# A change to a kernel

A Trainium2 kernel in raw Bass. Each change is traced through the code before it is run; then its result is given, and at the end why.

## The inputs

From the reference program:

~~~python
D_MODEL = 1024
BATCH = 1
SEQ = 512
DEPTH = 1
GLA_HEADS = 4
GLA_DK_HEAD = 64
GLA_DV_HEAD = 128
GLA_DK = GLA_HEADS * GLA_DK_HEAD
GLA_DV = GLA_HEADS * GLA_DV_HEAD
GLA_GATE_RANK = 16
GLA_GATE_TAU = 16.0
GLA_CHUNK = 64
SWA_Q_HEADS = 8
SWA_KV_HEADS = 2
SWA_HEAD_DIM = 64
SWA_WINDOW = 128
SWA_BLOCK = 128
SWA_Q_DIM = SWA_Q_HEADS * SWA_HEAD_DIM
SWA_KV_DIM = SWA_KV_HEADS * SWA_HEAD_DIM
POOL_GROUPS = 4
POOL_GROUP_DIM = 128
POOL_DIM = POOL_GROUPS * POOL_GROUP_DIM
POOL_WINDOWS = (2, 4, 8, 16)
N_BRANCHES = 3
D_FF = 2816
CONV_WIDTH = 3
RMS_EPS = 1e-6
SPLIT_SIZES = (GLA_DK, GLA_DK, GLA_DV, GLA_GATE_RANK, GLA_DV,
               SWA_Q_DIM, SWA_KV_DIM, SWA_KV_DIM,
               POOL_DIM,
               N_BRANCHES * D_MODEL)
N_IN = sum(SPLIT_SIZES)
SPLIT_POINTS = tuple(int(v) for v in np.cumsum(SPLIT_SIZES)[:-1])
DEPTH_2 = 2
CHUNK = 64
QBLOCK = 128
N_A = DEPTH_2 // 2
N_B = DEPTH_2 - N_A
FOX_HEADS = 16
FOX_HEAD_DIM = 64
MLA_HEADS = 16
CONV_W = 3
def setup_inputs(seed=0):
    out = dict(first_inputs(seed))
    for name, value in second_inputs(seed + 1).items():
        if name != "x":
            out[name + "_2"] = value
    return out
def setup_inputs(seed=0):
    import zlib
    import numpy as np
    out = dict(_drawn_inputs(seed))
    spreads = {}
    factors = {'gla_b_gate': 2.723,
     'swa_sinks': 6.131,
     'ffn_conv_b': 6.574,
     'fox_norm_2': 8.0,
     'kv_in_norm_2': 8.0,
     'kv_norm_2': 8.0,
     'mla_norm_2': 8.0,
     'q_norm_2': 8.0,
     'ffn_norm_2': 7.84,
     'ffn_conv_b_2': 8.0,
     'final_norm_2': 2.839}
    for name, (base, spread) in spreads.items():
        noise = np.random.default_rng([zlib.crc32(name.encode()), seed]).standard_normal(out[name].shape)
        drawn = base * np.exp(spread * noise) if base else spread * noise
        out[name] = __import__('jax').numpy.asarray(drawn.astype(out[name].dtype))
    for name, factor in factors.items():
        out[name] = (out[name] * factor).astype(out[name].dtype)
    return out
~~~

## The kernel

This version passes the check below. Parts that the changes do not touch are left out, as marked.

~~~python
from contextlib import ExitStack
import numpy as np
import concourse.bass as bass
from concourse import mybir
ALU = mybir.AluOpType
ACT = mybir.ActivationFunctionType
AX = mybir.AxisListType
F32 = mybir.dt.float32
F32R = mybir.dt.float32r
BF16 = mybir.dt.bfloat16
U8 = mybir.dt.uint8
P = 128
T = 512
NT = T // P
D = 1024
KD = D // P
# ... lines 17 to 21 left out
SLOT = BLOCKS * P
RING = 4
# ... lines 24 to 35 left out
    first = [("g", POOL, 0), ("g", POOL, 1), ("y", POOL, 0), ("y", POOL, 1), ("g", POOL, 2), ("g", POOL, 3),
             ("y", POOL, 2), ("g", POOL, 4), ("g", POOL, 5), ("y", POOL, 3), ("y", POOL, 4), ("g", POOL, 6),
             ("y", POOL, 5), ("y", POOL, 6), ("g", POOL, 7), ("g", SWA, 0), ("y", POOL, 7),
             ("g", SWA, 1), ("g", SWA, 2), ("g", SWA, 3), ("g", SWA, 4)]
# ... lines 40 to 51 left out
ROWS = ((1, 384, 128), (2, 0, 256), (1, 0, 384), (0, 0, 512))
# ... lines 53 to 56 left out
COLS = ((0, 0, 512), (1, 0, 384), (2, 0, 256), (1, 384, 128))
IN_HEAD = ("low", "sk", "k0", "k1")
# ... lines 59 to 65 left out
        col, out = 0, []
        for group, matrix, first, blocks in parts:
# ... lines 68 to 72 left out
        for first in range(0, blocks, BLOCKS):
# ... lines 74 to 85 left out
    for first in range(0, KD, 2):
# ... lines 87 to 133 left out
    for first in range(0, MLA_H, BLOCKS):
# ... lines 135 to 140 left out
CHUNK_PARTS, PARTS, DONE, FREED = [], {}, {}, []
_n = 0
for _chunk in linear_plan():
    for _group, _, _first, _blocks, _col in _chunk:
# ... lines 145 to 150 left out
PIECE = 512
# ... lines 152 to 155 left out
    bank, prior, last, turn = {}, {}, {}, 0
# ... lines 157 to 165 left out
        bank[group], prior[group] = b, last.get(b, 0)
        last[b] = DRAIN[group]
    return bank, prior
BANK, PRIOR = bank_table()
# ... lines 170 to 184 left out
def on_chip_model(nc, xT, weights, params, consts, masks16, masks8, gate_up, pool_w, rope, resets, outT):
    with ExitStack() as ctx:
        def sem(name):
            return ctx.enter_context(nc.semaphore(name))
# ... lines 189 to 201 left out
        WHI = low("WHI", [P, RING, SLOT], F32R)
        raw_at = low.at
        WLO = low("WLO", [P, RING, SLOT], F32R)
        RAW = nc.alloc_sbuf_tensor_at("RAW", [P, RING, SLOT], F32, offset=raw_at)
        arena = low.at
        keep = Region(arena + ARENA)
        X = keep("X", [P, KD, T])
# ... lines 209 to 215 left out
        SUMSQ = keep("SUMSQ", [P, T])
# ... lines 217 to 348 left out
        H = (as_tiles(HH), as_tiles(HL))
        H_OF = {"mla": (as_tiles(HMH), as_tiles(HML)), "ffnpre2": (as_tiles(HUH), as_tiles(HUL))}
        ACTS = [(as_tiles(ACTH), as_tiles(ACTL))] * 2 + [(as_tiles(ACTH2), as_tiles(*ACTL2_PARTS))]
        assert max(r.at for r in (mix, tmp, ffn, fox, mla)) <= arena + ARENA
        ps = ctx.enter_context(nc.psum_tensor("ps", [P, 8, T], F32))
        EX = ps[:, 6:8, :].rearrange("p a t -> p (a t)")
        par_in, w_in, x_in = sem("par_in"), [sem(f"w_in{s}") for s in range(RING)], [sem(f"x_in{n}") for n in range(KD // 2)]
        low_lo, second_in = sem("low_lo"), sem("second_in")
        const_in, first_in, first_hi = sem("const_in"), sem("first_in"), sem("first_hi")
        w_hi, w_lo = sem("w_hi"), sem("w_lo")
        lin_done, drained = sem("lin_done"), sem("drained")
        h_hi, h_lo, sq_done, sumsq, cleared = sem("h_hi"), sem("h_lo"), sem("sq_done"), sem("sumsq"), sem("cleared")
        stat_done, ln_done, rstd_done, x_done = sem("stat_done"), sem("ln_done"), sem("rstd_done"), sem("x_done")
        col_done, col_read = sem("col_done"), sem("col_read")
        g_l, g_z, g_act, g_dve = sem("g_l"), sem("g_z"), sem("g_act"), sem("g_dve")
        g_ex, g_dec, g_lev, g_s, g_sel = sem("g_ex"), sem("g_dec"), sem("g_lev"), sem("g_s"), sem("g_sel")
        g_kd, g_kt, g_kdt, g_ds, g_st, g_qe = (sem(n) for n in ("g_kd", "g_kt", "g_kdt", "g_ds", "g_st", "g_qe"))
        g_o, g_sq, g_ss, g_ln, g_rg, g_silu, g_r, g_hi = (
            sem(n) for n in ("g_o", "g_sq", "g_ss", "g_ln", "g_rg", "g_silu", "g_r", "g_hi"))
        s_s, s_m, s_e, s_p, s_t, s_turned, s_o, s_hi, s_y, s_dve = (
            sem(n) for n in ("s_s", "s_m", "s_e", "s_p", "s_t", "s_turned", "s_o", "s_hi", "s_y", "s_dve"))
        s_vt, s_values = sem("s_vt"), sem("s_values")
        p_dve, p_d, p_o, p_hi, p_y = (sem(n) for n in ("p_dve", "p_d", "p_o", "p_hi", "p_y"))
        gated, mer_dve, merged, merged_tiles = (sem(n) for n in ("gated", "mer_dve", "merged", "merged_tiles"))
        tap, conv_done, act_done, ffn_dve, acts = (sem(n) for n in ("tap", "conv_done", "act_done", "ffn_dve", "acts"))
        post_dve, ahead, first_h = sem("post_dve"), sem("ahead"), sem("first_h")
        a_s, a_m, a_e, a_p, a_t, a_pt, a_o, a_hi, a_rs = (
            sem(n) for n in ("a_s", "a_m", "a_e", "a_p", "a_t", "a_pt", "a_o", "a_hi", "a_rs"))
        f_act, f_dve, f_qk, f_v, f_y = (sem(n) for n in ("f_act", "f_dve", "f_qk", "f_v", "f_y"))
        fq_hi, fk_hi, f_cum, f_parts = (sem(n) for n in ("fq_hi", "fk_hi", "f_cum", "f_parts"))
        m_rot, m_dve, lat_hi, lat_done, m_y, cs_in = (
            sem(n) for n in ("m_rot", "m_dve", "lat_hi", "lat_done", "m_y", "cs_in"))
        q_hi, k_hi, kr_hi, rope_hi, head_ready = (sem(n) for n in ("q_hi", "k_hi", "kr_hi", "rope_hi", "head_ready"))
        sum_parts = sem("sum_parts")
# ... lines 383 to 388 stand in the diff
        SQ_AT, HH_AT, STAT_AT = {}, {}, {}
        n_sq = n_hh = 0
        for k, (site, squares, tiles) in enumerate(
                [("mixpre", 8, 8), ("mixpost", 8, 0), ("ffnpre0", 8, 8), ("ffnpost", 8, 0), ("fox", 8, 8),
                 ("ffnpre1", 8, 8), ("kvin", 8, 8), ("kvn", 2, 0), ("mla", 0, 8), ("qn", 6, 0), ("ffnpre2", 8, 8),
                 ("final", 8, 0)]):
            SQ_AT[site], HH_AT[site] = n_sq, n_hh
# ... lines 396 to 409 left out
        TOKEN_HALVES = (slice(0, T // 2), slice(T // 2, T))
        LAST_BANK, HALF_SUM, HALF_COL = (BANK[f"down2.{KD - 1}"], 5), (7, 6), (T // 2, 0)
        def by_block(sums):
            return sums.rearrange("p (n c) -> p n c", c=P)[:, :, 0]
        def chunk_cols(c):
            return max(col + blocks * P for _, _, _, blocks, col in CHUNK_PARTS[c])
# ... lines 416 to 424 left out
        def _(sp):
            def fetch(c):
                slot, cols = c % RING, chunk_cols(c)
                sp.dma_start(RAW[:, slot, 0:cols],
                             weights[c:c + 1, :, 0:cols].rearrange("a p n -> (a p) n")).then_inc(w_in[slot], 16)
            for n in range(KD // 2):
                if n == 0:
                    sp.dma_start(X[:, 0, :], xT[:, 0, :]).then_inc(x_in[0], 16)
                    sp.dma_start(RAW[:, 0, 0:PIECE], weights[0, :, 0:PIECE]).then_inc(first_in, 16)
                    sp.dma_start(X[:, 1, :], xT[:, 1, :]).then_inc(second_in, 16)
                else:
                    sp.dma_start(X[:, 2 * n:2 * n + 2, :], xT[:, 2 * n:2 * n + 2, :]).then_inc(x_in[n], 16)
                if n == 0:
                    sp.dma_start(RAW[:, 0, PIECE:2 * PIECE], weights[0, :, PIECE:2 * PIECE]).then_inc(w_in[0], 16)
# ... lines 439 to 446 left out
            sp.dma_start(PAR[:, PARAM["conv0"]:NPARAM], params[:, PARAM["conv0"]:NPARAM]).then_inc(const_in, 16)
            sp.dma_start(POOLW[:, :, :], pool_w).then_inc(const_in, 16)
            for c in range(RING, CHUNKS):
                sp.wait_ge(lin_done, FREED[c - RING])
                fetch(c)
                if c == chunk_of("kr"):
# ... lines 453 to 459 stand in the diff
        IN_TWO_PASSES = {"foxf": 2 * FOX_H, "kr": 64}
        def low_copies(group, buffer, slot, at, end):
            rows = IN_TWO_PASSES[group]
            return buffer[:, slot, at:end].rearrange("p (k c) -> p k c", c=2 * rows)[:, :, rows:2 * rows]
        def low_columns(buffer, slot, first):
            return buffer[:, slot, 0:2 * P].rearrange("p (k c) -> p k c", k=2)[:, :, first:first + 16]
        @block.gpsimd
# ... lines 467 to 477 stand in the diff
                        copies = low_copies(group, WHI, slot, first, end)
                        pool.tensor_tensor(copies, low_copies(group, RAW, slot, first, end), copies.bitcast(F32), ALU.subtract
                                           ).then_inc(w_lo, 1)
                        continue
                    w = slice(2 * P if c < KD // 2 and first == 0 else first, min(first + PIECE, cols))
                    if c < KD // 2 and first == 0:
                        pool.tensor_tensor(low_columns(WHI, slot, 16), low_columns(RAW, slot, 0),
# ... lines 485 to 490 stand in the diff
                pe.matmul(out, wh, hh, start=first, stop=False)
                pe.matmul(out, wh, hl, start=False, stop=False)
                return pe.matmul(out, wl, hh, start=False, stop=last)
            seen = [0]
            def weights_ready(c, end):
                pieces = LO_AT[c] + -(-end // PIECE)
                if pieces > seen[0]:
                    pe.wait_ge(w_lo, pieces)
                    seen[0] = pieces
# ... lines 500 to 502 left out
            def part(name, at, hi, lo, ready=None, tiles=None):
                c, first, blocks, col = PARTS[name][at]
                begin, end = tiles or (first, first + blocks)
                if begin == 0:
                    bank_free(name)
                slot, last = c % RING, at == len(PARTS[name]) - 1
                for k in range(begin, end):
                    n = k - first
                    w = slice(col + n * P, col + (n + 1) * P)
                    weights_ready(c, w.stop)
                    if ready:
                        pe.wait_ge(ready[0], ready[1] + k + 1)
                    if name in IN_TWO_PASSES:
                        pe.matmul(ps[:, BANK[name], :], WHI[:, slot, w], hi[k], start=k == 0, stop=False)
                        mm = pe.matmul(ps[:, BANK[name], :], WHI[:, slot, w], lo[k], start=False, stop=last and n == blocks - 1)
                        continue
                    mm = split_mm(ps[:, BANK[name], :], WHI[:, slot, w], WLO[:, slot, w], hi[k], lo[k],
                                  k == 0, last and n == blocks - 1)
                if end == first + blocks:
                    mm.then_inc(lin_done, 1)
            def first_tile(names, hi, lo, site):
                for name in names:
                    c, _, _, col = PARTS[name][0]
                    bank_free(name)
                    weights_ready(c, col + P)
                    pe.wait_ge(h_hi, HH_AT[site] + 1)
                    pe.matmul(ps[:, BANK[name], :], WHI[:, c % RING, col:col + P], hi[0], start=True, stop=False)
                    pe.matmul(ps[:, BANK[name], :], WLO[:, c % RING, col:col + P], hi[0], start=False, stop=False)
                pe.wait_ge(h_lo, HH_AT[site] + 1)
                for name in names:
                    c, _, _, col = PARTS[name][0]
                    pe.matmul(ps[:, BANK[name], :], WHI[:, c % RING, col:col + P], lo[0], start=False, stop=False
                              ).then_inc(lin_done, 1)
            def low_part(at, hi, lo, ready, tiles=None):
                c, first, blocks, col = PARTS["low"][at]
                begin, end = tiles or (first, first + blocks)
                for k in range(begin, end):
# ... lines 540 to 542 left out
                    if k:
                        pe.matmul(ps[0:16, BANK["low"], :], WHI[:, c % RING, w:w + 16], lo[k], start=False, stop=False,
                                  skip_group_check=True)
                    mm = pe.matmul(ps[0:32, BANK["low"], :], WHI[:, c % RING, w:w + 32], hi[k], start=k == 0,
                                   stop=k == KD - 1, skip_group_check=True)
                    if k == 0:
                        mm = pe.matmul(ps[0:16, BANK["low"], :], WHI[:, c % RING, w:w + 16], lo[k], start=False, stop=False,
                                       skip_group_check=True)
                if end == first + blocks:
                    mm.then_inc(lin_done, 1)
            def group(name, hi, lo, ready=None):
                for at in range(len(PARTS[name])):
                    part(name, at, hi, lo, ready)
            def token_part(name, at, width, hi, lo, last, rows, ready=None):
                c, first, blocks, col = PARTS[name][at]
# ... lines 558 to 560 left out
                for n, r in enumerate(rows):
                    o, q = ps[:, BANK[name], n * width:(n + 1) * width], slice(r * P, (r + 1) * P)
                    for m in range(blocks // per):
                        k, w = first // per + m, slice(col + m * width, col + (m + 1) * width)
                        weights_ready(c, w.stop)
                        if ready:
                            pe.wait_ge(ready[0], ready[1] + k + 1)
                        pe.matmul(o, hi[k][:, q], WHI[:, slot, w], start=k == 0, stop=False)
                        pe.matmul(o, lo[k][:, q], WHI[:, slot, w], start=False, stop=False)
                        mm = pe.matmul(o, hi[k][:, q], WLO[:, slot, w], start=False, stop=k == last - 1)
                mm.then_inc(lin_done, 1)
            def first_token_tile(names, hi, lo, site):
# ... lines 573 to 581 left out
                for r, name in enumerate(names):
                    q = slice(r * P, (r + 1) * P)
                    pe.matmul(ps[:, BANK[name], :], lo[0][:, q], WHI[:, slot, 0:T], start=False, stop=False
                              ).then_inc(lin_done, 1)
            def stats(site, n):
# ... lines 587 to 592 left out
                pe.matmul(ps[:, 7, :], ones, SUMSQ[:, :], start=True, stop=True).then_inc(stat_done, 1)
# ... lines 594 to 598 left out
            def spread(bank, blocks):
                for b in blocks:
                    mm = pe.transpose(ps[:, bank, b * P:(b + 1) * P], RCOL[:, b:b + 1].broadcast_to([P, P]), ident)
                return mm
# ... lines 603 to 605 left out
            def token_stats(site, n):
# ... lines 607 to 612 left out
                spread(7, range(NT)).then_inc(rstd_done, 1)
# ... lines 614 to 662 left out
            def gla_outputs():
# ... lines 664 to 670 left out
                for a in range(2):
                    for c in range(1, NCHUNK):
                        for h in (2 * a, 2 * a + 1):
                            rows = slice(h % 2 * 64, h % 2 * 64 + 64)
# ... lines 675 to 685 left out
            def pool_mix(g):
# ... lines 687 to 689 left out
                elif g:
# ... lines 691 to 693 left out
            def swa_scores(n):
                pe.wait_ge(s_turned, 4 * n) if n else pe.wait_ge(g_hi, 4 * GLA_H - 3)
                for h in (0, 4, 1, 5, 2, 6, 3, 7):
                    v, g = h // SWA_G, h % SWA_G
                    rows = slice(v * 64, v * 64 + 64)
# ... lines 699 to 703 left out
                for bank in range(2, 6):
                    if n:
                        mm = pe.matmul(ps[:, bank, :].rearrange("p (v k) -> p v k", v=2), M16[:, 0:P],
                                       M16[:, P:3 * P].unsqueeze(1).broadcast_to([P, 2, 2 * P]),
                                       start=False, stop=True, skip_group_check=True)
                    else:
                        for b, mask in ((0, 3), (1, 2)):
                            mm = pe.matmul(ps[:, bank, :].rearrange("p (v b k) -> p v b k", v=2, b=2)[:, :, b, :], M16[:, 0:P],
                                           M16[:, mask * P:(mask + 1) * P].unsqueeze(1).broadcast_to([P, 2, P]),
# ... lines 713 to 739 left out
            def branch(b, j):
                if j == 0:
                    if b == POOL:
                        pe.wait_ge(p_y, 4)
                    elif b == SWA:
                        pe.wait_ge(s_y, NT)
# ... lines 746 to 753 stand in the diff
                    low_part(at, *H, by_tile("mixpre"))
                    part("sk", at, *H, by_tile("mixpre"))
                else:
# ... lines 757 to 762 stand in the diff
            pe.wait_ge(zeroed, 2)
            stats("mixpre", 8)
            group("q0", *H)
            group("q1", *H)
            for at in range(NT):
                for r in range(NT):
# ... lines 769 to 775 left out
                elif at == 1:
# ... lines 777 to 893 left out
            def turn(n, B, probs):
                pe.wait_ge(a_p, n + 1)
                for bank, tiles in ((0, (0,)), (1, (1, 3)), (2, (2,))):
                    for j in tiles:
                        _, col, _ = COLS[j]
                        for i in range(j, NT):
                            rb, rc, _ = ROWS[i]
# ... lines 901 to 913 left out
            for k in range(1, KD):
                for r in range(NT):
                    if k == KD - 1 and r == 1:
                        pe.wait_ge(sumsq, SQ_AT["fox"] + KD + 2)
                        token_sums(7, 0, SUMSQ, range(NT), True, True).then_inc(stat_done, 1)
                    token_part(f"fv0.{r}", k, 512, *H, KD, (r,), by_tile("fox"))
                part("foxf", k, *H)
            for at in range(KD // 2):
                for r in range(NT):
                    token_part(f"fv1.{r}", at, 512, *H, KD, (r,))
                    if at == 0 and r == 0:
                        pe.wait_ge(inverted, 1 + SITES_BY_TOKEN.index("fox"))
                        spread(7, range(NT)).then_inc(rstd_done, 1)
# ... lines 927 to 933 left out
            def fox_mask(h, i, begins):
                bank, col, _ = ROWS[i]
# ... lines 936 to 1027 left out
            def mla_mask(n, i, begins):
                bank, col, _ = ROWS[i]
# ... lines 1030 to 1107 left out
            last, (hi, lo) = f"down2.{KD - 1}", ACTS[2]
            bank_free(last)
            def last_sum(n):
                pe.wait_ge(half_sq, n + 1)
                token_sums(HALF_SUM[n], HALF_COL[n], SQ[:, 1, :], (2 * n, 2 * n + 1), False, True).then_inc(half_sum, 1)
            def half_spread(n):
                pe.wait_ge(half_inv, n + 1)
                spread(HALF_SUM[n], (2 * n, 2 * n + 1)).then_inc(half_rstd, 1)
            for n, half in enumerate(TOKEN_HALVES):
                for c, first, blocks, _ in PARTS[last]:
                    for k in range(first, first + blocks):
                        w = slice((k - first) * P, (k - first + 1) * P)
                        weights_ready(c, w.stop)
                        mm = split_mm(ps[:, LAST_BANK[n], half], WHI[:, c % RING, w], WLO[:, c % RING, w],
                                      hi[k][:, half], lo[k][:, half], k == 0, k == KF - 1)
                        if n and k == 6:
                            pe.wait_ge(sumsq, SQ_AT["final"] + KD + 1)
                            for m in range(2):
                                token_sums(HALF_SUM[m], HALF_COL[m], SUMSQ, (2 * m, 2 * m + 1), True, False)
                            last_sum(0)
                        if n and k == 9:
                            half_spread(0)
                mm.then_inc(half_done, 1)
            keep_clock(4, 4)
            last_sum(1)
            keep_clock(4, 2)
            half_spread(1)
        @block.scalar
        def _(act):
            cast, warmed = [0], [1]
            def casts(last):
                for c in range(cast[0], min(last + 1, CHUNKS)):
                    slot, cols = c % RING, chunk_cols(c)
                    act.wait_ge(w_in[slot], 16 * (c // RING + 1))
                    act.activation(WHI[:, slot, 0:cols], RAW[:, slot, 0:cols], ACT.Copy).then_inc(w_hi, 1)
                cast[0] = max(cast[0], last + 1)
            def apart():
# ... lines 1145 to 1166 left out
            def h_tile(j, slot, gain, site, squares=True):
                apart()
                act.activation(H_OF.get(site, H)[0][j], tile(X, j), ACT.Copy, scale=par(gain, j)).then_inc(h_hi, 1)
                if squares:
                    square(j, slot, tile(X, j), site)
            def first_ahead(site, nxt):
                at = 3 * SITES_BY_TOKEN.index(site)
                act.activation(AHEAD[:, SCALED, :], tile(FB, 0), ACT.Copy, scale=par(site, 0)).then_inc(ahead, 1)
                act.activation(AHEAD[:, OLD_H, :], tile(X, 0), ACT.Copy, scale=par(nxt, 0)).then_inc(ahead, 1)
                act.wait_ge(ahead, at + 1)
                act.activation(AHEAD[:, ADDED_H, :], AHEAD[:, SCALED, :], ACT.Copy, scale=par(nxt, 0)).then_inc(ahead, 1)
            def new_tiles(done, nxt, between):
                for j in range(1, KD):
                    act.wait_ge(x_done, done + (j if j < 4 else j + 1))
                    apart()
                    act.activation(H[0][j], tile(X, j), ACT.Copy, scale=par(nxt, j)).then_inc(h_hi, 1)
                    between(j)
                    if j < 3:
                        square(j - 1, (j - 1) % 2, tile(X, j), nxt)
                    elif j == 3:
                        act.wait_ge(x_done, done + 4)
                        square(2, 0, tile(X, 0), nxt)
                    else:
                        square(j - 1, (j - 1) % 2, tile(X, j - 1), nxt)
                square(KD - 1, (KD - 1) % 2, tile(X, KD - 1), nxt)
            def fb_square(stage, j, site):
# ... lines 1193 to 1199 left out
                else:
                    act.wait_ge(lin_done, DONE[f"{stage}.{j}"])
                    square(j, j % 2, ps[:, BANK[f"{stage}.{j}"], :], site)
# ... lines 1203 to 1208 left out
            act.activation(RSTD[:, 0:1], SUMSQ[:, 0:1], ACT.Square).then_inc(warm, 1)
            act.wait_ge(warm, 1)
            act.wait_ge(par_in, 16)
            for n in range(KD // 2):
                act.wait_ge(x_in[n], 16)
                h_tile(2 * n, 0, "mixpre", "mixpre", False)
                if n == 0:
# ... lines 1216 to 1226 stand in the diff
            casts(chunk_of("v.0", 0))
            root("mixpre", D, RSTD)
            def gla_level(level):
                act.wait_ge(g_ex, level)
                act.activation(EX, EX, ACT.Exp).then_inc(g_dec, 1)
            casts(chunk_of("v.0", 2))
# ... lines 1233 to 1259 left out
            def pool_hi(g):
                act.wait_ge(p_o, g + 1)
                act.activation(YPH[:, g, :], ps[:, POOLED_BANK[g], :], ACT.Copy, scale=par("pscale", g)).then_inc(p_hi, 1)
                casts(chunk_of("r1") + g + 1)
            act.wait_ge(s_vt, 1)
            act.activation(SV[:, :, :], ps[:, 6, :].rearrange("p (n f) -> p n f", n=NT), ACT.Copy).then_inc(s_values, 1)
# ... lines 1266 to 1314 left out
            def swa_hi(n):
                act.wait_ge(s_o, n + 1)
                act.activation(YSH[:, :, n * P:(n + 1) * P],
                               ps[:, 6, :].rearrange("p (g q) -> p g q", g=4), ACT.Copy).then_inc(s_hi, 1)
# ... lines 1319 to 1396 left out
            act.activation(RSTD[:, :], ps[:, 7, :], ACT.Copy).then_inc(row_done, 1)
# ... lines 1398 to 1406 left out
            def copy_turned(n, B, turned):
                for b, length in enumerate((T, T, 2 * P)):
                    act.wait_ge(a_t, n * 3 + (b + 1))
                    act.activation(turned[:, b * T:b * T + length], ps[:, B + b, 0:length], ACT.Copy).then_inc(a_pt, 1)
# ... lines 1411 to 1420 left out
            def stage_values(p, r):
                apart()
                act.activation(VST[:, r, :, :], FV[:, :, bass.ds(p * P, P)], ACT.Copy).then_inc(f_v, 1)
# ... lines 1424 to 1436 left out
            def fox_pair(p, r):
# ... lines 1438 to 1454 left out
                act.activation(tile(FOH, p), ps[:, 7, :], ACT.Copy).then_inc(a_hi, 1)
# ... lines 1456 to 1473 left out
            for j in range(LORA_K):
                product(f"ckv{j}")
                act.activation(LH[:, j, :], CKV[:, j, :], ACT.Copy, scale=par("kvn", j)).then_inc(lat_hi, 1)
# ... lines 1477 to 1479 left out
            for j in range(QLORA_K):
                casts(chunk_of(f"dq.{j}") + 3)
                product(f"dq.{j}")
                act.activation(CQH[:, j, :], CQ[:, j, :], ACT.Copy, scale=par("qn", j)).then_inc(lat_hi, 1)
# ... lines 1484 to 1487 left out
            def query_hi(n):
                product(f"qn.{n}")
                act.activation(QNH[:, n % 2, :], QNF[:, n % 2, :], ACT.Copy).then_inc(q_hi, 1)
            def key_hi(n):
                product(f"kn.{n}")
                act.activation(KNP[:, n % 2, :], KNF[:, n % 2, 0:P], ACT.Copy)
                act.activation(KNH[:, n % 2, :], KNF[:, n % 2, :], ACT.Copy).then_inc(k_hi, 1)
            def rotated_hi(p):
                act.wait_ge(m_rot, p + 2)
                for h in range(2):
                    half = slice(64 * h, 64 * h + 64)
                    last = act.activation(QRHL[half, h, :], RT[half, :], ACT.Copy)
# ... lines 1500 to 1504 left out
            def mla_out(n):
                act.wait_ge(a_o, n + (FOX_H + 1))
                apart()
                act.activation(tile(MOH, n), ps[:, 4 + 3 * (n % 2), :], ACT.Copy).then_inc(a_hi, 1)
# ... lines 1509 to 1551 left out
            ffn(2, lambda j: square(j, j % 2, tile(X, j), "final"))
            early_table(ACT.Sqrt)
            act.wait_ge(sumsq, SQ_AT["final"] + KD - 1)
            late = TOKEN_HALVES[1]
            act.wait_ge(sq_done, SQ_AT["final"] + KD - 1)
            for j in range(KD - 1):
                act.activation(X[:, j, late], X[:, j, late], ACT.Copy, scale=par("final", j)).then_inc(late_gain, 1)
            for n, half in enumerate(TOKEN_HALVES):
                act.wait_ge(half_x, n + 1)
                act.activation(SQ[:, 1, half], X[:, KD - 1, half], ACT.Square).then_inc(half_sq, 1)
                if n:
                    act.wait_ge(half_sq, 2)
                    act.activation(X[:, KD - 1, half], X[:, KD - 1, half], ACT.Copy, scale=par("final", KD - 1)
                                   ).then_inc(late_gain, 1)
# ... lines 1566 to 1571 stand in the diff
            dve.sem_inc(acts, 1)
            dve.sem_inc(f_y, 1)
            dve.sem_inc(m_y, 2)
            clears = [0]
            def mul(out, a, b):
                return dve.tensor_tensor(out, a, b, ALU.mult)
            def stt(out, a, scalar, b, op0, op1):
                return dve.scalar_tensor_tensor(out, a, scalar, b, op0, op1)
            def clear_sum(site):
                if STAT_AT[site]:
                    dve.wait_ge(stat_done, STAT_AT[site])
                dve.memset(SUMSQ[:, :], 0.0).then_inc(cleared, 1)
                dve.wait_ge(cleared, STAT_AT[site] + 1)
            def add_square(j, slot, site):
                dve.wait_ge(sq_done, j + (SQ_AT[site] + 1))
                dve.wait_ge(sumsq, j + (SQ_AT[site] + 2))
                dve.tensor_tensor(SUMSQ[:, :], SUMSQ[:, :], SQ[:, slot, :], ALU.add).then_inc(sumsq, 1)
            def sum_in_parts(site):
                at = 2 * SITES_IN_PARTS.index(site)
                dve.wait_ge(sumsq, SQ_AT[site] + KD + 2)
                dve.tensor_copy(SUMHL[:, 0, :], SUMSQ[:, :]).then_inc(sum_parts, 1)
                dve.wait_ge(sum_parts, at + 1)
                dve.tensor_tensor(SUMHL[:, 1, :], SUMSQ[:, :], SUMHL[:, 0, :].bitcast(F32), ALU.subtract).then_inc(sum_parts, 1)
            def lo_tile(j, gain, site):
                dve.wait_ge(h_hi, j + (HH_AT[site] + 1))
                hi, lo = H_OF.get(site, H)
                stt(lo[j], tile(X, j), par(gain, j), hi[j].bitcast(F32), ALU.mult, ALU.subtract).then_inc(h_lo, 1)
# ... lines 1599 to 1621 left out
            def drain(name, out, factor=None):
                dve.wait_ge(lin_done, DONE[name])
                if factor is None:
                    mul(out, ps[:, BANK[name], :], RSTD[:, :]).then_inc(drained, 1)
                else:
                    stt(out, ps[:, BANK[name], :], factor, RSTD[:, :], ALU.mult, ALU.mult).then_inc(drained, 1)
            def drain_rows(name, out, r, rcol):
                dve.wait_ge(lin_done, DONE[name])
                dve.tensor_scalar(out, ps[:, BANK[name], :], rcol[:, r:r + 1], None, ALU.mult).then_inc(drained, 1)
# ... lines 1631 to 1634 left out
            def drain_by_token(name, out, rows, width, rcol):
                n = rows[1] - rows[0]
                dve.wait_ge(lin_done, DONE[name])
                mul(out, ps[:, BANK[name], :].rearrange("p (n w) -> p n w", n=n),
                    rcol[:, rows[0]:rows[1]].unsqueeze(2).broadcast_to([P, n, width])).then_inc(drained, 1)
            def exponents(size):
# ... lines 1641 to 1643 left out
                mid = b[:, :, 0, size - 1:size].broadcast_to([P, nb, size])
                dve.tensor_tensor(x[:, :, 1, :], b[:, :, 1, :], mid, ALU.subtract)
                return dve.tensor_tensor(x[:, :, 0, :], mid, b[:, :, 0, :], ALU.subtract)
            def select(level):
                for n, b in enumerate((0, 2, 1, 3)):
                    dve.wait_ge(g_s, 2 * level + n // 2 + 1)
                    m = M8[:, level * P:(level + 1) * P].unsqueeze(1).broadcast_to([P, 4, P])
# ... lines 1651 to 1662 left out
            dve.wait_ge(lin_done, DONE["low"])
            mul(FT[0:32, F_LOW, :], ps[0:32, BANK["low"], :], RSTD[0:32, :]).then_inc(drained, 1)
# ... lines 1665 to 1677 left out
            dve.tensor_scalar(GL[:, :], GZ[:, :], 1.0 / 16, None, ALU.mult).then_inc(g_dve, 1)
            dve.wait_ge(g_dve, 2)
            dve.tensor_tensor_scan(BC[:, :], RESET[:, :], GL[:, :], 0.0, ALU.mult, ALU.add).then_inc(g_dve, 1)
# ... lines 1681 to 1752 left out
            def pool_lo(g):
                dve.wait_ge(p_hi, g + 1)
                stt(YPL[:, g, :], ps[:, POOLED_BANK[g], :], par("pscale", g), YPH[:, g, :].bitcast(F32),
                    ALU.mult, ALU.subtract).then_inc(p_y, 1)
# ... lines 1757 to 1778 left out
            def weighted(b, j, target):
                n, y = GATE_AT[b, j], f"y{b}.{j}"
                dve.wait_ge(gated, n + 1)
                dve.wait_ge(lin_done, DONE[y])
                stt(target[:, :], ZG[n % GATES_KEPT][:, :], 1.0, ps[:, BANK[y], :], ALU.add, ALU.mult).then_inc(drained, 1)
                dve.wait_ge(drained, DRAIN[y])
            def branch(b, j):
# ... lines 1786 to 1790 left out
                if b == GLA:
                    dve.tensor_scalar(tile(MH, j), ACC[j][:, :], 0.5, None, ALU.mult).then_inc(merged, 1)
# ... lines 1793 to 1820 left out
            def swa_max(n):
# ... lines 1822 to 1824 left out
                dve.tensor_scalar(NMX[:, :], MX[:, :], -1.0, None, ALU.mult).then_inc(s_m, 1)
                dve.tensor_tensor(DS[:, :], par("sink", 0, 8), MX[:, :], ALU.subtract).then_inc(s_m, 1)
            def swa_normalise(n):
# ... lines 1828 to 1830 left out
                mul(SP[:, :, :], SP[:, :, :], DEN[:, :].unsqueeze(2).broadcast_to([P, 8, 2 * P])).then_inc(s_p, 1)
# ... lines 1832 to 1870 left out
            def ffn(f):
# ... lines 1872 to 1874 left out
                for q in range(KF):
# ... lines 1876 to 1889 left out
                    hi, lo = ACTS[f]
                    steps(dve.tensor_scalar(hi[q], CV[:, 1, :], 1.0, None, ALU.mult))
                    dve.tensor_tensor(lo[q], CV[:, 1, :], hi[q].bitcast(F32), ALU.subtract).then_inc(acts, 1)
            def post_norm(site, nxt, done):
# ... lines 1894 to 1898 left out
                def scaled(j):
                    stt(tile(FB, j), tile(FB, j), par(site, j), ps[:, 7, :], ALU.mult, ALU.mult).then_inc(post_dve, 1)
                def added(j):
                    dve.wait_ge(post_dve, j + (done + 1))
                    dve.tensor_tensor(tile(X, j), tile(X, j), tile(FB, j), ALU.add).then_inc(x_done, 1)
# ... lines 1904 to 1915 left out
            def post_norm_ahead(site, nxt, done):
# ... lines 1917 to 1923 left out
                def scaled(j):
                    stt(tile(FB, j), tile(FB, j), par(site, j), ps[:, 7, :], ALU.mult, ALU.mult).then_inc(post_dve, 1)
                def added(j, source, scaled_before):
                    dve.wait_ge(post_dve, done + scaled_before)
                    dve.tensor_tensor(tile(X, j), tile(X, j), source, ALU.add).then_inc(x_done, 1)
# ... lines 1929 to 1954 left out
            def into_x(stage, site, gain, tiles=KD):
                clear_sum(site)
                for j in range(tiles):
                    name = f"{stage}.{j}"
                    dve.wait_ge(lin_done, DONE[name])
                    dve.tensor_tensor(tile(X, j), tile(X, j), ps[:, BANK[name], :], ALU.add).then_inc(drained, 1)
# ... lines 1961 to 1965 left out
            def into_fb(stage, site):
                clear_sum(site)
                for j in range(KD):
                    name = f"{stage}.{j}"
                    dve.wait_ge(lin_done, DONE[name])
                    if j == KD - 1:
                        dve.wait_ge(sq_done, SQ_AT[site] + KD)
                    dve.tensor_scalar(tile(FB, j), ps[:, BANK[name], :], 1.0, None, ALU.mult).then_inc(drained, 1)
# ... lines 1974 to 2136 left out
            def drain_k(n):
                name = f"kn.{n}"
                dve.wait_ge(lin_done, DONE[name])
                mul(KNF[:, n % 2, :], ps[:, BANK[name], :], RSTDK[:, :]).then_inc(drained, 1)
# ... lines 2141 to 2187 left out
            dve.wait_ge(lin_done, DONE["qr.0"])
            dve.tensor_scalar(QRS[:, :], ps[:, BANK["qr.0"], :], MLA_SCALE, None, ALU.mult).then_inc(drained, 1)
# ... lines 2190 to 2222 left out
            def last_add(n):
                half = TOKEN_HALVES[n]
                dve.wait_ge(half_done, n + 1)
                dve.tensor_tensor(X[:, KD - 1, half], X[:, KD - 1, half], ps[:, LAST_BANK[n], half], ALU.add
# ... lines 2227 to 2230 left out
            def last_scaled(n, tiles):
                half = TOKEN_HALVES[n]
                dve.wait_ge(half_x, n + 1)
                dve.wait_ge(half_rstd, n + 1)
                for j in tiles:
                    stt(X[:, j, half], X[:, j, half], par("final", j), ps[:, HALF_SUM[n], half], ALU.mult, ALU.mult
                        ).then_inc(out_ready, 1)
            late = TOKEN_HALVES[1]
            last_add(0)
            last_inverse(0)
            last_scaled(0, range(6))
            last_add(1)
            last_scaled(0, range(6, KD))
# ... lines 2244 to 2250 stand in the diff
def groups_of(w, cols):
    w = w[:, cols]
    return w.reshape(w.shape[0] // P, P, w.shape[1]).transpose(1, 0, 2).reshape(P, -1)
def weight_chunks(i):
    w_in = i["w_in"][0]
    r = np.arange
    at = np.cumsum([0, 256, 256, 512, 16, 512, 512, 128, 128, 512, 3072])
# ... lines 2258 to 2262 left out
    low_w[:, 0:16] = w_in[:, low:low + 16]
    put("low", low_w, 0)
    put("sk", w_in, sk)
    for h in range(2):
        put(f"k{h}", w_in, k + h * P)
        put(f"q{h}", w_in, q + h * P)
    put("v", w_in, v, 512)
    head = [np.concatenate([sq + g * 64 + r(64), sq + (SWA_G + g) * 64 + r(64)]) for g in range(4)]
    for g in range(4):
        m[f"sq{g}"] = groups_of(w_in, head[g])
        put(f"pu{g}", w_in, pu + g * P)
        put(f"r{g}", w_in, gate_r + g * P)
    put("sv", w_in, sv)
# ... lines 2276 to 2278 left out
    for j in range(KD):
        for b in range(3):
            put(f"g{b}.{j}", w_in, gates + b * D + j * P)
# ... lines 2282 to 2295 left out
    for first in range(0, P, FOX_H):
# ... lines 2297 to 2313 left out
    for c, parts in enumerate(CHUNK_PARTS):
        for _, matrix, first, blocks, col in parts:
# ... lines 2316 to 2329 left out
    for first in range(0, P, FOX_H):
# ... lines 2331 to 2386 left out
    out = nc.dram_tensor("outT", (P, KD, T), F32, kind="ExternalOutput").ap()
# ... lines 2388 to 2391 left out
~~~

## The check

Each version is built for the chip and then run in the instruction-level simulator with its race detector on. The run must end, and the outputs must be finite and agree with the reference within bounds. A version can fail by a data race, a semaphore race, a deadlock, NaN or inf, wrong values, a read of memory that it has not written, or a refusal by the build. The simulator fills memory that was never written with NaN and refuses most reads of bytes that still belong to an earlier tile. The race detector takes semaphore waits and drains, with what follows from them, as order. Queue order serves between TensorE's matmuls and transposes, except in the row-tile case below; on another engine it does not order a compute instruction's write after an earlier compute instruction's read, whatever the distance. It also counts as data races, when nothing orders them, two engines on one PSUM bank and 32-partition quadrant, reads included; two matmuls from different row tiles of one tiling mode into one bank and quadrant; and two Pool instructions in which different Q7 cores both read or both write the same 16 partitions, the cores being counted from each operand's start partition. A wait on an engine's compute instruction covers its earlier compute instructions. Most reads of SBUF or PSUM bytes last written under another tensor's name are refused, padding included.

## Change 1, to the kernel above

~~~diff
--- before.py
+++ after.py
@@ -383,6 +383,7 @@
         waited, warm, zeroed = sem("waited"), sem("warm"), sem("zeroed")
         out_done, out_ready = sem("out_done"), sem("out_ready")
         late_gain = sem("late_gain")
+        late_scale, late_out = sem("late_scale"), sem("late_out")
         half_done, half_x, half_sq, half_sum, half_std, half_inv, half_rstd = (
             sem(n) for n in ("half_done", "half_x", "half_sq", "half_sum", "half_std", "half_inv", "half_rstd"))
         inverted, row_done = sem("inverted"), sem("row_done")
@@ -453,7 +454,7 @@
                     sp.wait_ge(drained, DRAIN["down1.7"])
                     sp.dma_start(CS[:, :, :], rope).then_inc(cs_in, 16)
             for n, half in enumerate(TOKEN_HALVES):
-                for j in range(0, KD, 2):
+                for j in range(0, KD - 2 * n, 2):
                     sp.wait_ge(out_ready, n * KD + j + 2)
                     sp.dma_start(outT[:, j:j + 2, half], X[:, j:j + 2, half]).then_inc(out_done, 16)
             sp.wait_ge(out_done, 16 * KD)
@@ -467,11 +468,11 @@
         def _(pool):
             for c in range(CHUNKS):
                 slot, cols = c % RING, chunk_cols(c)
-                if c:
+                if c > 1:
                     pool.wait_ge(w_hi, c + 1)
                 for first in range(0, cols, PIECE):
-                    if c == 0:
-                        pool.wait_ge(w_hi, 1) if first else pool.wait_ge(first_hi, 1)
+                    if c < 2:
+                        pool.wait_ge(w_hi, c + 1) if first else pool.wait_ge(first_hi, c + 1)
                     end = min(first + PIECE, cols)
                     group = next((g for g, _, _, _, col in CHUNK_PARTS[c] if g in IN_TWO_PASSES and col <= first), None)
                     if group:
@@ -485,6 +486,11 @@
                                            low_columns(WHI, slot, 0).bitcast(F32), ALU.subtract).then_inc(low_lo, 1)
                     pool.tensor_tensor(WLO[:, slot, w], RAW[:, slot, w], WHI[:, slot, w].bitcast(F32), ALU.subtract
                                        ).then_inc(w_lo, 1)
+            late_rows = X[:, KD - 2:KD, TOKEN_HALVES[1]]
+            pool.wait_ge(late_gain, KD)
+            pool.wait_ge(late_scale, 1)
+            pool.tensor_tensor(late_rows, late_rows, SUMSQ[:, 0:T // 2].unsqueeze(1).broadcast_to([P, 2, T // 2]), ALU.mult
+                               ).then_inc(late_out, 1)
         @block.tensor
         def _(pe):
             def split_mm(out, wh, wl, hh, hl, first, last):
@@ -746,8 +752,23 @@
                     else:
                         pe.wait_ge(g_hi, 4 * GLA_H)
                 group(f"y{b}.{j}", *branches[b])
+            def first_heads(names, hi, lo):
+                pe.wait_ge(w_hi, 1)
+                for name in names:
+                    col = PARTS[name][0][3]
+                    for k in range(2):
+                        w = slice(col + k * P, col + (k + 1) * P)
+                        pe.matmul(ps[:, BANK[name], :], WHI[:, 0, w], hi[k], start=k == 0, stop=False)
+                        pe.matmul(ps[:, BANK[name], :], WHI[:, 0, w], lo[k], start=False, stop=False)
+                for name in names:
+                    col = PARTS[name][0][3]
+                    weights_ready(0, col + 2 * P)
+                    for k in range(2):
+                        mm = pe.matmul(ps[:, BANK[name], :], WLO[:, 0, col + k * P:col + (k + 1) * P], hi[k],
+                                       start=False, stop=False)
+                    mm.then_inc(lin_done, 1)
             pe.wait_ge(zeroed, 1)
-            for _ in range(3):
+            for _ in range(2):
                 pe.matmul(ps[:, 7, :], QT[:, 0:P], QT[:, 0:T], start=True, stop=True)
             for at in range(KD // 2):
                 if at:
@@ -757,6 +778,8 @@
                     for k in range(2):
                         low_part(0, *H, by_tile("mixpre"), (k, k + 1))
                         part("sk", 0, *H, by_tile("mixpre"), (k, k + 1))
+                    first_heads(IN_HEAD[2:], *H)
+                    continue
                 for name in IN_HEAD[2:]:
                     part(name, at, *H, by_tile("mixpre"))
             pe.wait_ge(const_in, 8 * 16)
@@ -1216,11 +1239,14 @@
                     act.wait_ge(first_in, 16)
                     act.activation(WHI[:, 0, 0:PIECE], RAW[:, 0, 0:PIECE], ACT.Copy).then_inc(first_hi, 1)
                     act.wait_ge(second_in, 16)
+                elif n == 1:
+                    act.wait_ge(w_in[1], 16)
+                    act.activation(WHI[:, 1, 0:PIECE], RAW[:, 1, 0:PIECE], ACT.Copy).then_inc(first_hi, 1)
                 h_tile(2 * n + 1, 1, "mixpre", "mixpre", False)
-                if n == 0:
-                    act.wait_ge(w_in[0], 16)
-                    act.activation(WHI[:, 0, PIECE:2 * PIECE], RAW[:, 0, PIECE:2 * PIECE], ACT.Copy).then_inc(w_hi, 1)
-                    cast[0] = 1
+                if n < 2:
+                    act.wait_ge(w_in[n], 16)
+                    act.activation(WHI[:, n, PIECE:2 * PIECE], RAW[:, n, PIECE:2 * PIECE], ACT.Copy).then_inc(w_hi, 1)
+                    cast[0] = n + 1
                 casts(n)
                 for j in (2 * n, 2 * n + 1):
                     square(j, j % 2, tile(X, j), "mixpre")
@@ -1566,6 +1592,10 @@
                 act.wait_ge(half_sum, n + 1)
                 act.activation(RCOL[:, 2 * n:2 * n + 2], by_block(ps[:, HALF_SUM[n], HALF_COL[n]:HALF_COL[n] + T // 2]), ACT.Sqrt,
                                bias=con("eps"), scale=1.0 / D).then_inc(half_std, 1)
+            act.wait_ge(half_rstd, 2)
+            act.activation(SUMSQ[:, 0:T // 2], ps[:, HALF_SUM[1], late], ACT.Copy).then_inc(late_scale, 1)
+            act.wait_ge(late_out, 1)
+            act.dma_start(outT[:, KD - 2:KD, late], X[:, KD - 2:KD, late]).then_inc(out_done, 16)
         @block.vector
         def _(dve):
             dve.sem_inc(sumsq, 2)
@@ -2244,7 +2274,7 @@
             last_inverse(1)
             dve.wait_ge(late_gain, KD)
             dve.wait_ge(half_rstd, 2)
-            for first, end in ((0, 2), (2, 4), (4, 6), (6, 8)):
+            for first, end in ((0, 2), (2, 4), (4, 6)):
                 rows = X[:, first:end, late]
                 dve.tensor_tensor(rows, rows, ps[:, HALF_SUM[1], late].unsqueeze(1).broadcast_to([P, end - first, T // 2]), ALU.mult
                                   ).then_inc(out_ready, end - first)
~~~

### Trace

1. The hunks, in order.
 - New semaphores `late_scale` and `late_out`.
 - SP output loop: the second half runs `range(0, KD - 2 * n, 2)`, so tiles 6 and 7 of the late half leave SP.
 - Pool: chunk 1 now waits per piece, on `first_hi` 2 and then `w_hi` 2.
 - Pool tail: one multiply of X tiles 6 and 7, late columns, by `SUMSQ[:, 0:256]`; it increments `late_out`.
 - PE: new `first_heads` for k0 and k1 of chunk 0, with the WHI products first and the WLO products after; warm-up matmuls go from 3 to 2; `continue` skips the old `part` calls at `at == 0`.
 - ACT start: chunk 1 is cast in two pieces, using `w_in[1]`, `first_hi` and `w_hi`.
 - ACT tail: wait `half_rstd` 2, copy `ps[:, HALF_SUM[1], late]` to SUMSQ, wait `late_out`, DMA tiles 6 and 7 out.
 - DVE tail: the late loop drops `(6, 8)`.

2. ACT casts. For n=0, `first_hi` goes to 1 after columns 0:512 of slot 0, and `w_hi` to 1 after 512:1024; `cast[0]` = 1 and `casts(0)` does nothing. For n=1, ACT waits `w_in[1]` 16, casts 0:512 of slot 1 (`first_hi` = 2), then after `h_tile(3, ...)` waits the same 16, casts 512:1024 (`w_hi` = 2) and sets `cast[0]` = 2. `casts(1)` is `range(2, 2)`. For n=2, `casts(2)` takes chunk 2 and `w_hi` = 3. The count is still one per chunk. The old path also waited `16 * (1 // 4 + 1)` = 16 on `w_in[1]`, so the fetch count matches. Nothing in the start-up waits on a later ACT instruction.

3. Pool, chunks 0 to 2. Could Pool read an uncast WHI piece? Chunk 1, first=0, waits `first_hi` 2 and touches only columns below 512, the `low_columns` region 0:256 included. First=512 waits `w_hi` 2. Chunk 2 takes `if c > 1`, `w_hi` 3. ACT's second piece, 512:1024, does not overlap Pool's write to `low_columns(WHI, slot, 16)`. Each piece read has its own increment in front of it.

4. `first_heads`. The parts of chunk 0 are low, sk, k0 and k1, two blocks each: k0 at column 512, k1 at 768. `pe.wait_ge(w_hi, 1)` covers WHI 512:1024. The rows `hi[0]`, `hi[1]` were awaited by `part("sk", 0, ..., by_tile("mixpre"))` with k = 0 and 1, and `low_part` multiplies `lo[0]` and `lo[1]` before this point; its wait lines (540 to 542) and `by_tile` are left out. Then `weights_ready(0, 768)` needs `LO_AT[0] + 2` pieces, and k1 (1024) also two. Pool's two `w_lo` increments for chunk 0 supply them without any need of PE.

5. Groups and counts there. Each bank gets start=True at k=0 and no stop; later `part(name, at, ...)` calls start at k=2 with start=False and close the group. k0 and k1 each add one `lin_done`, after low and sk, in the old order, so DONE keeps its values. `bank_free` is no longer called for k0 and k1; these are first users of their banks, where `last.get(b, 0)` gives a prior drain of 0, so no drain is lost. The warm-up writes to bank 7 are also PE instructions, and queue order serves there. All products are kept, merely summed in another order.

6. Output counts. SP issues 4 DMAs for the early half and 3 for the late one (j = 0, 2, 4); ACT adds one. Eight times 16 is 128 = `16 * KD`. The late SP waits are 10, 12 and 14; `out_ready` gets 8 from `last_scaled(0, ...)` and 6 from the DVE loop, 14 in all. The final wait needs every increment, so the two issuing engines cannot satisfy it early.

7. Pool tail. All operands are in SBUF: X tiles 6 and 7, columns 256:512, and SUMSQ columns 0:256 broadcast over two tiles. `late_gain` 8 = 7 from the `range(KD - 1)` loop plus 1 for tile 7, so both rows carry their gain. `late_scale` 1 follows the ACT write. The DVE loop now stops at tile 5, so it does not touch these bytes. ACT's DMA waits `late_out`, and SP no longer sends the same tiles.

8. Reuse of SUMSQ. Does ACT overwrite it while PE still reads? PE's `token_sums(HALF_SUM[m], ..., SUMSQ, ...)` precedes `half_spread(1)`, whose `half_rstd` increment to 2 is what ACT waits for. A wait on an engine's compute instruction covers its earlier compute instructions, and PE had itself waited `sumsq` for DVE's last add. That overwrite is ordered.

9. ACT's PSUM read. `HALF_SUM` = (7, 6), so ACT reads bank 6, columns 256:512, all 128 partitions. PE's write by `spread(6, (2, 3))` is ordered before by `half_rstd` 2. Who else is on bank 6? DVE, after `dve.wait_ge(late_gain, KD)` and `dve.wait_ge(half_rstd, 2)`, runs three `tensor_tensor` with `ps[:, HALF_SUM[1], late]` as operand: the same bank, the same four quadrants.

10. Is there an order between them? ACT before DVE would need DVE to wait on `late_scale` or a later ACT increment. DVE's waits are `late_gain` 8, whose last increment comes in the ACT loop before the copy, and `half_rstd` 2 from PE. DVE before ACT would need ACT to wait on `out_ready`; ACT waits only on `half_rstd` 2 and, after the copy, `late_out`, which comes from Pool. Pool's chain rests on `late_gain` and `late_scale`, not on DVE. Neither direction has an edge, and both engines are released by the same PE increment, with three DVE reads in a row, so they overlap in time as well. The Trainium skill's PSUM page says that two different engines on one bank and quadrant collide, ScalarE read with VectorE read included, and that the readers mostly get wrong data. The check counts this as a data race.

11. Before this change only DVE read bank 6 after the spread; ACT's `Sqrt` on columns 0:256 comes earlier, and `last_inverse(1)` depends on it through `half_std`. The new copy has no such chain.

12. Weighing. The start-up hunks, the counts and the SUMSQ reuse close on printed lines. The one fault is ACT's copy out of bank 6 beside DVE's late multiplies, unordered on every schedule. The forecast is a data race of the PSUM bank kind, near the end of the kernel.

Verdict before the run: it fails with a data race (chance of passing: 4 in 100).

### Result

The version failed with a data race.

~~~text
PsumBankConflict: PSUM bank conflict (core 0): DVE READ(ps) and the earlier Activation READ(ps) both use PSUM bank 6, partitions 0-31, and nothing orders them: the earlier instruction is Activation instruction #1222 and engine DVE is only synchronized with Activation instructions through #1221.
Prior Instruction I-16267 : ACT Activation wait:S[half_rstd]>=2 out=[dt.float32@SUMSQ_60_set:[[512, 128], [1, 256]]] in=[dt.float32@ps_set+3328:[[4096, 128], [1, 256]], 0, 1, 0] func=ActivationFunctionType.Copy  update:S[late_scale]++1
Current Instruction I-19700 : DVE TensorTensor out=[dt.float32@X_54_set+256:[[4096, 128], [512, 2], [1, 256]]] in=[dt.float32@X_54_set+256:[[4096, 128], [512, 2], [1, 256]], dt.float32@ps_set+3328:[[4096, 128], [0, 2], [1, 256]]] op=AluOpType.mult  update:S[out_ready]+=2
~~~

## Trying a fix

Steps 9 and 10 found this fault: Activation instruction #1222 is the copy that waits `half_rstd` 2, and DVE, synchronized only through #1221, multiplies from bank 6. DVE must wait for `late_scale` 1; the reverse order would delay the copy behind the whole DVE loop.

~~~diff
--- before.py
+++ after.py
@@ -2275,4 +2275,5 @@
             dve.wait_ge(late_gain, KD)
             dve.wait_ge(half_rstd, 2)
+            dve.wait_ge(late_scale, 1)
             for first, end in ((0, 2), (2, 4), (4, 6)):
                 rows = X[:, first:end, late]
~~~

The increment of `late_scale` sits on the copy itself, so all three DVE reads of bank 6 follow it. No cycle arises: the copy needs only `half_rstd` 2, for which DVE's share, `last_inverse(1)`, stands before the new wait. No count changes, and Pool still proceeds beside DVE on other X tiles. What remains is a fault hidden by this one in the start-up pieces or the Pool tail, where some lines are left out; that seems unlikely. Chance of passing: 90 in 100.

The patched version passed the check.

The run confirms that one wait on `late_scale` orders the two readers of bank 6 and that no second fault was hidden; the patched version was not run on a chip. The argument that no cycle arises rested on `last_inverse`, whose body is left out; the run ended, so the new wait makes no deadlock. The patch cures the fault and keeps every hunk. It gives up the overlap of ACT's copy with DVE's late multiplies. A second spread into a bank that DVE does not read could keep them apart instead. No hunk was tested alone.

## Why change 1 failed

The deciding rule is in the check's text and on the Trainium skill's PSUM page: two engines on one bank and 32-partition quadrant need an order, reads against reads included. Before the change only DVE read bank 6 at this point; ACT's `Sqrt` read comes ahead through `half_std`, as far as the printed lines show; the body of `last_inverse` is left out. A chip would be exposed too: the page's measurements have ScalarE read with VectorE read raising the collision error, with mostly wrong data for colliding readers when streams overlap. This kernel on a chip: not run.

The trace in hindsight. The forecast was right, and steps 9 and 10 decided it. Step 2's "Nothing in the start-up waits on a later ACT instruction" is loosely worded: Pool and PE do wait on ACT increments, such as `pool.wait_ge(w_hi, c + 1)`. Read as a claim about ACT's own waits it holds on the printed lines, which wait on DMA semaphores and on `warm`, an earlier increment of ACT itself; the bodies of `apart` and `square` are left out. Step 4 rested partly on left-out lines of `low_part` and `by_tile`, and step 5 on the left-out body of `bank_free`, so step 12 says too much where it has the start-up hunks "close on printed lines". The patched version keeps the start-up hunks, the SUMSQ reuse, the Pool multiply and the output counts and passes, which settles those for the simulator.

To carry over. When a second engine is given a copy of a PSUM operand that another engine is reading, look for a semaphore path between the two readers: a shared release from the producer orders neither before the other, and two engines' reads of one bank and quadrant can collide too.
